# A change to a kernel

A Trainium2 kernel in raw Bass. Each change is traced through the code before it is run; then its result is given, and at the end why.

## The inputs

From the reference program:

~~~python
D_MODEL = 2048
BATCH = 1
SEQ = 256
DEPTH = 2
HEAD_DIM = 128
N_MIX_HEADS = D_MODEL // HEAD_DIM
A_HEADS = 3 * N_MIX_HEADS // 4
A_WIDTH = A_HEADS * HEAD_DIM
B_GROUPS = N_MIX_HEADS - A_HEADS
B_GROUP_DIM = HEAD_DIM
B_WIDTH = B_GROUPS * B_GROUP_DIM
EVEN_IN_WIDTH = 3 * A_WIDTH + B_WIDTH
DILATED_CONFIGS = ((128, 1), (512, 4), (2048, 16))
C_HEADS = D_MODEL // (2 * HEAD_DIM)
C_QK_WIDTH = C_HEADS * 2 * HEAD_DIM
C_V_DIM = 2 * HEAD_DIM
ODD_IN_WIDTH = 2 * C_QK_WIDTH + C_HEADS * C_V_DIM
D_FF = 4 * D_MODEL
NUM_BUCKETS = 32
MAX_DISTANCE = 1024
BIAS_HEADS = A_HEADS + C_HEADS
Q_BLOCK = 128
NORM_EPS = 1e-6
NEG_INF = -1e30
N_EVEN = (DEPTH + 1) // 2
N_ODD = DEPTH // 2
kernel_name = "hybrid_dilated_fourier_diffattn_encoder"
_drawn_inputs = setup_inputs
def setup_inputs(seed: int = 0) -> dict:
    key = jax.random.key(seed)
    ks = jax.random.split(key, 20)
    f32 = jnp.float32
    nrm = lambda k, shape, s: jax.random.normal(k, shape, f32) * s
    return {
        'x': nrm(ks[0], (BATCH, SEQ, D_MODEL), 1.0),
        'norm_mix_g': 1.0 + nrm(ks[1], (DEPTH, D_MODEL), 0.02),
        'norm_ffn_g': 1.0 + nrm(ks[2], (DEPTH, D_MODEL), 0.02),
        'norm_final_g': 1.0 + nrm(ks[3], (D_MODEL,), 0.02),
        'rel_bias_table': nrm(ks[4], (NUM_BUCKETS, BIAS_HEADS), 0.3),
        'w_in_even': nrm(ks[5], (N_EVEN, D_MODEL, EVEN_IN_WIDTH), D_MODEL ** -0.5),
        'w_fnet': nrm(ks[6], (N_EVEN, B_GROUPS, B_GROUP_DIM, B_GROUP_DIM), B_GROUP_DIM ** -0.5),
        'w_out_even': nrm(ks[7], (N_EVEN, D_MODEL, D_MODEL), D_MODEL ** -0.5),
        'w_qkv_odd': nrm(ks[8], (N_ODD, D_MODEL, ODD_IN_WIDTH), D_MODEL ** -0.5),
        'lambda_q1': nrm(ks[9], (N_ODD, HEAD_DIM), 0.1),
        'lambda_k1': nrm(ks[10], (N_ODD, HEAD_DIM), 0.1),
        'lambda_q2': nrm(ks[11], (N_ODD, HEAD_DIM), 0.1),
        'lambda_k2': nrm(ks[12], (N_ODD, HEAD_DIM), 0.1),
        'subln_g': 1.0 + nrm(ks[13], (N_ODD, C_V_DIM), 0.02),
        'w_out_odd': nrm(ks[14], (N_ODD, D_MODEL, D_MODEL), D_MODEL ** -0.5),
        'w_ff1': nrm(ks[15], (DEPTH, D_MODEL, D_FF), D_MODEL ** -0.5),
        'w_ff2': nrm(ks[16], (DEPTH, D_FF, D_MODEL), 0.5 * D_FF ** -0.5),
    }
def setup_inputs(seed=0):
    import zlib
    import numpy as np
    out = dict(_drawn_inputs(seed))
    spreads = {}
    factors = {'norm_mix_g': 3.287,
     'norm_ffn_g': 3.589,
     'norm_final_g': 8.68,
     'lambda_q1': 3.092,
     'subln_g': 35.814,
     'lambda_q2': 3.531}
    for name, (base, spread) in spreads.items():
        noise = np.random.default_rng([zlib.crc32(name.encode()), seed]).standard_normal(out[name].shape)
        drawn = base * np.exp(spread * noise) if base else spread * noise
        out[name] = __import__('jax').numpy.asarray(drawn.astype(out[name].dtype))
    for name, factor in factors.items():
        out[name] = (out[name] * factor).astype(out[name].dtype)
    return out
~~~

## The kernel

This version passes the check below. Parts that the changes do not touch are left out, as marked.

~~~python
from contextlib import ExitStack
import math
import numpy as np
import concourse.bass as bass
from concourse import mybir
F32 = mybir.dt.float32
F32R = mybir.dt.float32r
ALU = mybir.AluOpType
ACT = mybir.ActivationFunctionType
AX_X = mybir.AxisListType.X
P = 128
D = 2048
SEQ = 256
KT = D // P
QT = SEQ // P
A_HEADS, GROUPS, C_HEADS = 12, 4, 8
# ... lines 17 to 22 left out
LINE = 2 * SEQ
QUAD = 32
QUADS = P // QUAD
# ... lines 26 to 39 left out
VECTOR0, VECTOR1 = A_HEADS - 2, LEAN1
# ... lines 41 to 83 left out
def trunk(nc, first_x, x_fm, x_tok, opening, weights, final_gain, subln, lambdas, positions, w_fnet,
          channel_dft, position_dft, identity, out):
    ctx = ExitStack()
    with ctx:
# ... lines 88 to 91 left out
        def sem(name):
            return ctx.enter_context(nc.semaphore(name))
# ... lines 94 to 136 left out
        q_t = sb("q_t", [P, 2, SEQ], F32R)
        k_t = sb("k_t", [P, 2, SEQ], F32R)
        logits = sb("logits", [P, 2, QT, SEQ])
        probs = logits
        wf = logits[:, 1, :, :].rearrange("p t (g e) -> p (t g) e", e=P)
        ch_dft = logits[:, 0, :, 0:P]
        turned = logits[:].rearrange("p m t k -> p (m t) k")
        turned_blocks = logits[:].rearrange("p m t (a i r) -> p a (m t) i r", a=QT, i=QUADS)
        x_blocks = x[:].rearrange("p t (k j c) -> p t k j c", j=QUADS, c=QUAD)
        u_all = pos_dft[:, 1, :, :].rearrange("p t c -> p (t c)")
        u_t, u_middle = u_all[:, 0:SEQ], u_all[:, SEQ + 1:SEQ + 1 + P]
        u_fold = logits[:, 1, 1, :].rearrange("p (r t) -> p r t", r=2)
        mixed_fold = mixed[:, 0, :].rearrange("p (r e) -> p r e", r=2)
        row_max = sb("row_max", [P, 2, QT])
        neg_max = sb("neg_max", [P, 2, QT])
        row_sum = sb("row_sum", [P, 2, QT])
        row_inv = sb("row_inv", [P, 2, QT])
        lam_inv = sb("lam_inv", [P, QT])
        part0, o_norm = pos_dft[:, 0, :, :], pos_dft[:, 1, :, :]
        attn = sb("attn", [P, QT, SEQ])
        attn_t = sb("attn_t", [P, 2, QT, SEQ], F32R)
        hidden_tok = bias[:, C_HEADS:C_HEADS + 2, :, :].rearrange("p a t k -> p a (t k)")
        hidden_blocks = hidden_tok.rearrange("p t (k j c) -> p t k j c", j=QUADS, c=QUAD)
        turned_attn = sb("turned_attn", [P, 2 * SEQ])
        attn_blocks0 = attn[:].rearrange("p t k -> p (t k)")
        attn_blocks1, out_blocks, turned_out = (bias[:, C_HEADS + i, :, :].rearrange("p t k -> p (t k)") for i in range(3))
        o_sq = mixed
        o_stats = sb("o_stats", [P, 3, QT])
        o_sum, o_mean, o_inv = (o_stats[:, i, :] for i in range(3))
        acc = [pb(f"acc{i}", [P, 2 * SEQ]) for i in range(2)]
        ps_scores = [pb(f"ps_scores{i}", [P, QT, SEQ]) for i in range(2)]
        ps_attn_t = pb("ps_attn_t", [P, QT, SEQ])
        ps_v = pb("ps_v", [P, 2 * SEQ])
        ps_o = pb("ps_o", [P, 2 * SEQ])
        ps_aux = pb("ps_aux", [P, 2 * SEQ])
        scores_flat = [ps_scores[i][:].rearrange("p t k -> p (t k)") for i in range(2)]
        attn_flat = ps_attn_t[:].rearrange("p t k -> p (t k)")
        v_banks = ((ps_v[:], scores_flat[1]), (ps_aux[:], ps_v[:]))
        out_banks = ((ps_v[:], acc[0][:]), (scores_flat[0], scores_flat[1])) * 2
        ffn_banks = ((scores_flat[0], scores_flat[1]), (ps_v[:], acc[1][:])) * 2
# ... lines 177 to 184 stand in the diff
        tokens_landed = [sem(f"tokens_landed{t}") for t in range(QT)]
        open_hi, open_lo, open_used = sem("open_hi"), sem("open_lo"), sem("open_used")
        hi_ready, lo_ready = sem("hi_ready"), sem("lo_ready")
        w_used = sem("w_used")
        acc_free = sem("acc_free")
        copy_ready = sem("copy_ready")
        scaled = sem("scaled")
        up_first_done, rectified, squared = sem("up_first_done"), sem("rectified"), sem("squared")
        hidden_turned = sem("hidden_turned")
        mid_hi, mid_ready = sem("mid_hi"), sem("mid_ready")
        gx_hi, gx_ready = sem("gx_hi"), sem("gx_ready")
        first_rows_done, last_rows_done = sem("first_rows_done"), sem("last_rows_done")
        x_done, x_turned = sem("x_done"), sem("x_turned")
        x_folded, sums_ready = sem("x_folded"), sem("sums_ready")
        sq_done = sem("sq_done")
        mean_ready, inv_ready = sem("mean_ready"), sem("inv_ready")
        bcast_ready, rstd_ready = sem("bcast_ready"), sem("rstd_ready")
        v_first_done, v_hi_ready, v_split = sem("v_first_done"), sem("v_hi_ready"), sem("v_split")
        scores_ready, scores_read = sem("scores_ready"), sem("scores_read")
        max_done, neg_ready, exp_done = sem("max_done"), sem("neg_ready"), sem("exp_done")
# ... lines 205 to 212 stand in the diff
        u_steps, u_folded = sem("u_steps"), sem("u_folded")
        mix1_ready, mix_copied, mix2_ready = sem("mix1_ready"), sem("mix_copied"), sem("mix2_ready")
        small_landed, tab_landed, dft_landed = sem("small_landed"), sem("tab_landed"), sem("dft_landed")
        pos_landed = sem("pos_landed")
        ones_ready = sem("ones_ready")
        map_ready, map_copied = sem("map_ready"), sem("map_copied")
        line_ready, line_copied, line_stored = sem("line_ready"), sem("line_copied"), sem("line_stored")
        bias_first, bias_rest, bias_second = sem("bias_first"), sem("bias_rest"), sem("bias_second")
        lam_steps, lam_sum_ready, lam_exp_ready = sem("lam_steps"), sem("lam_sum_ready"), sem("lam_exp_ready")
        gain_row_landed, y_gained = sem("gain_row_landed"), sem("y_gained")
        y_ready, y_act_ready = sem("y_ready"), sem("y_act_ready")
        y_stored = sem("y_stored")
        def v_of(group):
            return v_second if group == 1 else v_tok
        def load_bias(eng, landed, line_head, first, last):
            for t in range(QT):
                src = bass.AP(bias_line.tensor, line_head * LINE + P * t, [[1, P], [LINE, last - first], [1, SEQ]])
                eng.dma_start(bias[:, first:last, t, :], src).then_inc(landed, 16)
        def store_rows(eng, t, lo, hi):
            eng.dma_start(out.rearrange("(t p) d -> p t d", p=P)[:, t, lo:hi], y[:, t, lo:hi]).then_inc(y_stored, 16)
        def columns(g):
            return slice(g * WIDE, (g + 1) * WIDE)
        def by_vector(n):
            return 0 < n <= VECTOR0 or A_HEADS <= n < A_HEADS + VECTOR1
        def vector_turns(n):
            return min(max(n - 1, 0), VECTOR0) + min(max(n - A_HEADS, 0), VECTOR1)
        def tensor_turns(n):
            return n - vector_turns(n)
        def attn_of(n):
            return probs[:, 0, :, :] if n < A_HEADS else attn[:]
        def blocks_out(flat):
            return flat.rearrange("p (j t a r) -> p t a j r", j=QUADS, t=QT, a=QT)
        def blocks_in(source):
            return source.rearrange("p t (a j c) -> p t a j c", a=QT, j=QUADS)
        def turned_tile(flat, j):
            return flat.rearrange("p (i t a r) -> p a t i r", i=QUADS, t=QT, a=QT)[:, j, :, :, :]
        def turned_rows(flat, kt):
            return turned_tile(flat, kt)[:, ::-1, ::-1, ::-1]
        def token_blocks(tile):
            return tile.rearrange("p (t i r) -> p t i r", t=QT, i=QUADS)
        def out_of(h, j):
            return turned_tile(turned_out, j) if h < VECTOR1 else attn_flat[:, j * SEQ:(j + 1) * SEQ]
        def head_out(tile, h):
            return token_blocks(tile) if h < VECTOR1 else tile
# ... lines 257 to 264 left out
                    sp.wait_ge(open_lo, RAW_SLOTS * (slot + 1))
                else:
                    sp.wait_ge(lo_ready, 2 * (u - RAW_SLOTS + 1) - N0 + 2 * o)
                sp.dma_start(raw[:, slot, :], weights[u - OPEN + o]).then_inc(raw_landed[slot], 16)
            for c, (lo, hi) in enumerate(CHUNKS):
                if c != 1:
                    sp.dma_start(raw_open[:, lo:hi, :], opening[:, lo:hi, :]).then_inc(open_landed[c], 16)
                if c:
                    sp.dma_start(x_first[:, lo:hi, :], x_fm[:, lo:hi, :]).then_inc(x_landed[c], 16)
            for u in range(OPEN, 7):
                load(u)
            sp.wait_ge(line_stored, 16)
            load_bias(sp, bias_first, 0, 0, BIAS_FIRST)
            for u in range(7, OPEN + 2 * RAW_SLOTS):
                load(u)
            sp.wait_ge(sq_done, SQUARES)
            load_bias(sp, bias_rest, BIAS_FIRST, BIAS_FIRST, A_HEADS)
            sp.wait_ge(sums_ready, 1)
            for t in range(QT):
                sp.dma_start(x[:, t, :], x_tok[:, t, :]).then_inc(tokens_landed[t], 16)
            with sp.Fori(2, UNITS // RAW_SLOTS - 1) as i:
                for s in range(RAW_SLOTS):
                    load(RAW_SLOTS + s, RAW_SLOTS * i)
            for i, rows in enumerate(Y_DVE):
                sp.wait_ge(y_ready, i + 1)
                store_rows(sp, *rows)
            sp.wait_ge(y_stored, 16 * len(Y_DVE + Y_ACT))
        @block.gpsimd
        def _(pool):
            pool.memset(ones[:], 1.0)
            pool.memset(token_parts[:, :, COL_GROUPS:], EPS)
            pool.memset(minus_half[:], -0.5).then_inc(ones_ready, 1)
            pool.wait_ge(open_lo, KT // 2)
            pool.dma_start(ident[:], identity).then_inc(small_landed, 16)
            pool.dma_start(lam_in[:], lambdas).then_inc(small_landed, 16)
            pool.dma_start(sub_gain_in[:], subln).then_inc(small_landed, 16)
            pool.wait_ge(open_lo, KT)
            pool.dma_start(wf[:], w_fnet.rearrange("g c e -> c g e")).then_inc(dft_landed, 16)
            pool.dma_start(ch_dft, channel_dft).then_inc(dft_landed, 16)
            pool.dma_start(pos_dft[:, 0, :, :], position_dft).then_inc(pos_landed, 16)
            pool.wait_ge(ones_ready, 1)
# ... lines 306 to 337 stand in the diff
                exchange_attn(n)
            token_inverse(N_FFN0)
            token_inverse(N_MIX1)
            for h in range(C_HEADS):
                if h < VECTOR1:
                    exchange_attn(A_HEADS + h)
                output_inverse(h)
                if h < VECTOR1:
                    exchange_output(h)
            token_inverse(N_FFN1)
            pool.wait_ge(hidden_turned, QUADS * 2 * UP_GROUPS)
            pool.dma_start(gain_row, bass.AP(final_gain.tensor, 0, [[0, P], [1, D]])).then_inc(gain_row_landed, 16)
            for t in range(QT):
                pool.wait_ge(mean_ready, N_FINAL + t + 1)
                pool.tensor_tensor(rstd_col[:, t:t + 1], mean_sq[:, t:t + 1], minus_half[:, t:t + 1], ALU.pow
                                   ).then_inc(inv_ready, 1)
        @block.scalar
        def _(act):
            def split_hi(n, o=0):
                u, part = n // 2, n % 2
                if part == 0:
                    act.wait_ge(raw_landed[u % RAW_SLOTS], 16 * (u // RAW_SLOTS) + 16 // RAW_SLOTS * o)
                if n >= N0 + RING:
                    act.wait_ge(w_used, n - RING + 1 - N0 + 2 * o)
                else:
                    act.wait_ge(open_used, OPEN_RING + 2 * (n - N0 + 1))
                act.activation(w_hi[:, n % RING, :], raw[:, u % RAW_SLOTS, part * HALF:(part + 1) * HALF],
                               ACT.Copy).then_inc(hi_ready, 1)
            def copy_cross(u, w, o=0, ow=0):
                act.wait_ge(w_used, 2 * u + 2 - N0 + 2 * o)
                act.wait_ge(acc_free, w + ow)
                act.activation(copied[:], acc[w % 2][:, SEQ:], ACT.Copy).then_inc(copy_ready, 1)
            def narrow(u, w, o=0, ow=0, before=(), first=(), second=()):
                for step in before:
                    step()
                split_hi(2 * u + 4, o)
                for step in first:
                    step()
                copy_cross(u, w, o, ow)
                split_hi(2 * u + 5, o)
# ... lines 378 to 390 left out
            def hi_gx(n, k, source):
                act.activation(gx[:, k, 0:SEQ], source, ACT.Copy, scale=gain[:, n, bass.ts(k, 1)]).then_inc(gx_hi, 1)
            def square_tokens(count, t, g):
                if count:
                    act.wait_ge(sq_done, count)
                act.activation(squares_out, x[:, t, columns(g)], ACT.Square, scale=1.0 / math.sqrt(D), accum_out=token_parts[:, t, g:g + 1]
                               ).then_inc(sq_done, 1)
            def squares(n, group, g):
                def step():
                    for t in range(QT):
                        act.wait_ge(x_done, QT * group + t + 1)
                        square_tokens(SQUARES * n + QT * g + t, t, g)
                return step
            def turned_hi(n, g):
                def step():
                    act.wait_ge(x_turned, QUADS * (groups_turned(n, g) + 1))
                    for j in range(TILES):
                        hi_gx(n, TILES * g + j, turned[:, j, :])
                return step
            def values_hi(layer, group, count):
                def step():
                    act.wait_ge(inv_ready, (N_MIX0, N_MIX1)[layer] + 1)
                    for t in range(QT):
                        if t == 0:
                            act.wait_ge(v_first_done, count + 1)
                        elif count == 0:
                            act.wait_ge(open_used, KT)
                        else:
                            act.wait_ge(w_used, values_end(layer, group))
                        act.activation(v_of(group)[:, 0, t, :], v_banks[layer][t], ACT.Copy,
                                       scale=rstd_col[:, t:t + 1]).then_inc(v_hi_ready, 1)
                return step
            def exps(m, s, heads_before):
                def step():
                    act.wait_ge(neg_ready, s + 1)
                    act.wait_ge(attn_ready, QT * heads_before)
                    for t in range(QT):
                        act.activation(probs[:, m, t, :], logits[:, m, t, :], ACT.Exp, bias=neg_max[:, m, t:t + 1],
                                       accum_out=row_sum[:, m, t:t + 1]).then_inc(exp_done, 1)
                return step
            def copy_attn(n):
# ... lines 432 to 438 stand in the diff
                    else:
                        act.wait_ge(pt_ready, tensor_turns(n) + 1)
                        act.activation(attn_t[:, 0, :, :], ps_attn_t[:, :, ::-1], ACT.Copy).then_inc(pt_copied, 1)
                return step
            act.dma_start(head[:], first_x).then_inc(x_landed[0], 16)
            act.dma_start(raw_open[:, 1:2, :], opening[:, 1:2, :]).then_inc(open_landed[1], 16)
            act.dma_start(table_rows[:, 0:LINE + HEADS], positions).then_inc(tab_landed, 16)
            act.wait_ge(ones_ready, 1)
            act.activation(first_act[:], ones[:, 0:1], ACT.Copy)
            def open_hi_part(k):
                if k in CHUNK_OF:
                    act.wait_ge(open_landed[CHUNK_OF[k]], 16)
                if k >= OPEN_RING:
                    act.wait_ge(open_used, k - OPEN_RING + 1)
                act.activation(hi_open[:, k % OPEN_RING, :], raw_open[:, k, :], ACT.Copy).then_inc(open_hi, 1)
            for k in range(KT):
                if k in CHUNK_OF and k:
                    act.wait_ge(x_landed[CHUNK_OF[k]], 16)
                if k:
                    act.wait_ge(gx_hi, k)
                    hi_gx(N_MIX0, k, x_first[:, k, :])
                open_hi_part(k)
                if k == 3:
                    act.wait_ge(line_ready, 1)
                    act.activation(line, scores_flat[0][0:HEADS, :], ACT.Copy).then_inc(line_copied, 1)
                    act.wait_ge(line_copied, 1)
                    act.dma_start(bias_line, line).then_inc(line_stored, 16)
            def feature_squares(b):
                if b == 0:
                    act.activation(x_squares[:, 0, 0:SEQ], summed, ACT.Square, scale=1.0 / math.sqrt(D)
                                   ).then_inc(sq_done, 1)
                k = max(4 * b, 1)
                act.activation(x_squares[:, b, (k - 4 * b) * SEQ:],
                               x_first[:, k:4 * b + 4, :].rearrange("p k c -> p (k c)"),
                               ACT.Square, scale=1.0 / math.sqrt(D)).then_inc(sq_done, QT if b else 1)
            feature_squares(0)
            split_hi(8)
            feature_squares(1)
            split_hi(9)
            feature_squares(2)
# ... lines 479 to 540 left out
            def rectify(J, u, oJ, o):
                def step():
                    act.wait_ge(inv_ready, (N_FFN0, N_FFN1)[J >= UP_GROUPS] + 1)
                    act.wait_ge(hidden_turned, QUADS * J + QUADS * oJ)
# ... lines 545 to 548 left out
                            act.wait_ge(w_used, 2 * u + 2 - N0 + 2 * o)
                        act.activation(hidden_tok[:, t, :], up_banks[J % COL_GROUPS][t], ACT.Relu,
                                       scale=rstd_col[:, t:t + 1]).then_inc(rectified, 1)
                    for t in range(QT):
                        act.wait_ge(rectified, QT * J + t + 1 + QT * oJ)
                        act.activation(hidden_tok[:, t, :], hidden_tok[:, t, :], ACT.Square).then_inc(squared, 1)
                return step
            def hi_hidden(J, g, oJ):
                def step():
                    act.wait_ge(hidden_turned, QUADS * (J + 1) + QUADS * oJ)
                    for j in range(0, TILES, 2):
                        f = TILES * g + j
                        act.activation(mid[:, f:f + 2, 0:SEQ], turned[:, j:j + 2, :], ACT.Copy).then_inc(mid_hi, 2)
                return step
            def up_group(J, u, g, m, n, o=0, oJ=0, om=0):
                start = [squares(n, groups_before(n) - 1, COL_GROUPS - 1)] if n is not None else []
                before = [turned_hi(n, COL_GROUPS - 1)] if n is not None else []
                if g:
                    before = [hi_hidden(J - 1, g - 1, oJ)]
                quarter(u, o, first=start)
                quarter(u + 1, o, first=before)
                quarter(u + 2, o)
                quarter(u + 3, o, first=[rectify(J, u + 3, oJ, o)])
            def down_group(u, G, g, J, m, o=0, oG=0, om=0):
                for q in range(4):
                    quarter(u + q, o, first=[hi_hidden(J, COL_GROUPS - 1, oG)] if (g, q) == (0, 1) else [])
            def last_hidden(J):
                return (none, dict(first=[hi_hidden(J, COL_GROUPS - 1, 0)]), none, none)
            feed_forward(act, 0, up_group, down_group)
            wide_stage(U_QKV1 - KT, G_OUT1 - COL_GROUPS, N_MIX1, last_hidden(UP_GROUPS - 1))
            def o_squares(h):
                def step():
                    act.wait_ge(o_ready, A_HEADS + h + 1)
                    if h:
                        act.wait_ge(osq_done, QT * h)
                    else:
                        act.wait_ge(sq_done, SQUARES * (N_MIX1 + 1))
                    for t in range(QT):
                        act.activation(o_sq[:, t, :], ps_o[:, t * SEQ:(t + 1) * SEQ], ACT.Square,
                                       accum_out=o_sum[:, t:t + 1]).then_inc(osq_done, 1)
                return step
# ... lines 590 to 596 stand in the diff
                        act.activation(head_out(mid[:, 2 * h + j, 0:SEQ], h), out_of(h, j), ACT.Copy,
                                       scale=sub_gain[:, j:j + 1]).then_inc(mid_hi, 1)
                return step
            quarter(U_QKV1, first=[squares(N_MIX1, G_OUT1 - 1, COL_GROUPS - 1)])
            quarter(U_QKV1 + 1, first=[turned_hi(N_MIX1, COL_GROUPS - 1)])
            quarter(U_QKV1 + 2)
            quarter(U_QKV1 + 3, second=[values_hi(1, 0, 3)])
            for h in range(C_HEADS):
                u, w, n, s = head1_unit(h), head1_narrow(h), A_HEADS + h, A_HEADS + 2 * h
                lean_before = h - 1 >= LEAN1
                last_values = [values_hi(1, VALUES_LAST, 3 + VALUES_LAST)] if h == LEAN1 else []
                if h == 0:
                    narrow(u, w)
                    narrow(u + 1, w + 1)
                    narrow(u + 2, w + 2, first=[exps(0, s, n)])
                elif not lean_before:
                    narrow(u, w)
                    narrow(u + 1, w + 1, first=[copy_attn(n - 1)])
                    narrow(u + 2, w + 2, first=[exps(0, s, n)])
                else:
                    narrow(u, w, first=[exps(1, s - 1, n - 1)])
                    narrow(u + 1, w + 1, second=[copy_attn(n - 1)])
                    narrow(u + 2, w + 2, first=[exps(0, s, n)])
                if lean_before:
                    narrow(u + 3, w + 3, before=[o_squares(h - 1)], second=[hi_att1(h - 2), hi_att1(h - 1)])
                elif h:
                    narrow(u + 3, w + 3, before=[o_squares(h - 1)], second=last_values)
                else:
                    narrow(u + 3, w + 3)
                if h < LEAN1:
                    last = h % V_HEADS1 == V_HEADS1 - 1
                    group_v = h // V_HEADS1 + 1
                    quarter(u + 4, first=[exps(1, s + 1, n)])
                    now = last and h < LEAN1 - 1
                    quarter(u + 5, second=([hi_att1(h - 1)] if h else []) +
                            ([values_hi(1, group_v, 3 + group_v)] if now else []))
            end = C_HEADS - 1
            wide_stage(U_OUT1, G_OUT1, N_FFN1,
                       (dict(first=[exps(1, A_HEADS + 2 * end + 1, HEADS - 1)]), dict(first=[copy_attn(HEADS - 1)]),
                        dict(before=[o_squares(end)], first=[hi_att1(end)]), none))
# ... lines 637 to 656 left out
        def _(dve):
# ... lines 658 to 689 left out
            def heads_part(w, dst, n, scale=1.0):
                def step():
# ... lines 692 to 697 left out
                    dve.tensor_copy(dst[:, 0, :], proj_full[:]).then_inc(qk_hi, 1)
                    dve.wait_ge(qk_hi, n + 1)
                    dve.tensor_tensor(dst[:, 1, :], proj_full[:], dst[:, 0, :].bitcast(F32), ALU.subtract
# ... lines 701 to 715 left out
            def lo_gx(n, k, source, hi_to):
                dve.wait_ge(gx_hi, KT * n + hi_to + 1)
                dve.scalar_tensor_tensor(gx[:, k, SEQ:], source, gain[:, n, bass.ts(k, 1)],
                                         gx[:, k, 0:SEQ].bitcast(F32), ALU.mult, ALU.subtract).then_inc(gx_ready, 1)
            def turned_lo(n, g):
                def step():
                    for j in range(TILES):
                        k = TILES * g + j
                        lo_gx(n, k, turned[:, j, :], k + 1 - j % 2)
                return step
            def turn_x(n, group, g, i):
                def step():
# ... lines 728 to 737 left out
                    for j in range(QUADS):
                        ins = dve.transpose(turned_blocks[j * QUAD:(j + 1) * QUAD, :, :, i, :],
                                            x_blocks[i * QUAD:(i + 1) * QUAD, :, TILES * g:TILES * (g + 1), j, :])
# ... lines 741 to 775 left out
            def score_rows(m, s, exps_before, head):
                def step():
# ... lines 778 to 780 left out
                    if 0 < s < A_HEADS:
                        if by_vector(s - 1):
                            dve.wait_ge(attn_blocked, vector_turns(s))
# ... lines 784 to 793 left out
            def lo_attn(n):
                def step():
                    dve.wait_ge(pt_copied, n + 1)
                    if by_vector(n):
                        for kt in range(QT):
                            ins = dve.tensor_tensor(token_blocks(attn_t[:, 1, kt, :]), turned_rows(turned_attn, kt),
# ... lines 800 to 810 left out
            dve.tensor_scalar(gx[:, 0, 0:SEQ], summed, gain[:, N_MIX0, 0:1], None, ALU.mult).then_inc(gx_hi, 1)
            for k in range(KT):
                lo_gx(N_MIX0, k, x_first[:, k, :] if k else summed, k)
                open_lo_part(k)
            dve.wait_ge(ones_ready, 1)
            dve.wait_ge(small_landed, 16 * 3)
            dve.tensor_tensor(lam_prod[:], lam_in[:, 0:4:2], lam_in[:, 1:4:2], ALU.mult).then_inc(lam_steps, 1)
            dve.tensor_scalar(sub_gain[:], sub_gain_in[:], 1.0 - LAMBDA_INIT, None, ALU.mult).then_inc(lam_steps, 1)
            def fold_squares(b, blocks, cols):
                dve.wait_ge(*blocks)
                dve.tensor_tensor(x_squares[:, 0, 0:cols], x_squares[:, 0, 0:cols], b, ALU.add).then_inc(x_folded, 1)
            split_lo(8)
            fold_squares(x_squares[:, 1, :], (sq_done, QT * 2), 4 * SEQ)
            split_lo(9)
            for b in range(2, KT // 4):
                dve.wait_ge(sq_done, QT * (b + 1))
                fold_squares(x_squares[:, b, :], (x_folded, b - 1), 4 * SEQ)
            fold_squares(x_squares[:, 0, 2 * SEQ:4 * SEQ], (x_folded, 3), 2 * SEQ)
            fold_squares(x_squares[:, 0, SEQ:2 * SEQ], (x_folded, 4), SEQ)
            split_lo(10)
            dve.wait_ge(sums_ready, 1)
            dve.tensor_scalar(mean_sq[:], ps_aux[:, SEQ:SEQ + QT], EPS, None, ALU.add).then_inc(mean_ready, 1)
            split_lo(11)
            def negative_lambda():
                dve.wait_ge(lam_exp_ready, 1)
                dve.tensor_tensor(lam_diff[:], lam_exp[:, 1:2], lam_exp[:, 0:1], ALU.subtract).then_inc(lam_steps, 1)
                dve.wait_ge(lam_steps, 3)
                dve.tensor_scalar(neg_lam[:], lam_diff[:], -LAMBDA_INIT, None, ALU.add).then_inc(lam_steps, 1)
            def normalise(h):
                def step():
                    dve.wait_ge(exp_done, QT * (h + 1))
                    if h:
                        dve.wait_ge(attn_ready, QT * h)
                    dve.reciprocal(row_inv[:, 0, :], row_sum[:, 0, :]).then_inc(soft_steps, 1)
                    dve.wait_ge(soft_steps, h + 1)
                    for t in range(QT):
                        dve.tensor_scalar(probs[:, 0, t, :], probs[:, 0, t, :], row_inv[:, 0, t:t + 1], None, ALU.mult
                                          ).then_inc(attn_ready, 1)
                return step
            def turn_attn(n):
                def step():
# ... lines 852 to 858 stand in the diff
            def lo_part(tile, source):
                def step():
                    dve.wait_ge(mid_hi, MADE0[tile] + 1)
                    dve.tensor_tensor(mid[:, tile, SEQ:], source, mid[:, tile, 0:SEQ].bitcast(F32),
                                      ALU.subtract).then_inc(mid_ready, 1)
                return step
            def lo_att0(h):
                return lo_part(h, ps_o[:, 0:SEQ])
            def lo_mix(g):
                return lo_part(A_HEADS + g, ps_aux[:, 0:SEQ])
            def clear_fold():
                dve.wait_ge(map_ready, 1)
                dve.memset(u_fold[:, 1, 0:1], 0.0).then_inc(u_steps, 1)
                dve.memset(u_all[:, SEQ:SEQ + 1 + P], 0.0).then_inc(u_steps, 1)
            q, k = q_t[:, :, ::-1], k_t[:]
            for h in range(A_HEADS):
                if h == 2:
                    clear_fold()
                u, w, g = head0_unit(h), head0_narrow(h), h - MIX_HEAD0
                to_q, to_k = heads_part(w, q, 2 * h, SCALE), heads_part(w + 1, k, 2 * h + 1)
                if h == 0:
                    narrow(u, w, to_q, before=[values_lo(0, 0, 0)], first=[token_rstd(N_MIX0)])
                    narrow(u + 1, w + 1, to_k)
                    dve.wait_ge(bias_first, 16 * QT)
                else:
                    narrow(u, w, to_q, second=([lo_att0(h - 2)] if h > 1 else []) +
                           ([negative_lambda] if h == 1 else []))
                    narrow(u + 1, w + 1, to_k, second=([lo_mix(g - 1)] if g > 0 else []) + [lo_attn(h - 1)])
                if h == BIAS_FIRST:
                    dve.wait_ge(bias_rest, 16 * QT)
                softmax = [score_rows(0, h, QT * h, h), normalise(h)] + ([turn_attn(h)] if by_vector(h) else [])
                if g >= 0:
                    narrow(u + 2, w + 2, fourier_part(w + 2, g), first=softmax)
                else:
                    last = h % V_HEADS0 == V_HEADS0 - 1
                    group = h // V_HEADS0 + 1
                    quarter(u + 2, first=softmax, second=[values_lo(0, group, group)] if last else [])
            def wide_stage(u0, g0, n, banks, last):
                for g in range(COL_GROUPS):
                    for q in range(4):
# ... lines 899 to 918 left out
            def turn_hidden(J, m, i, oJ=0, om=0):
                def step():
# ... lines 921 to 925 left out
                    for j in range(QUADS):
                        ins = dve.transpose(turned_blocks[j * QUAD:(j + 1) * QUAD, :, :, i, :],
                                            hidden_blocks[i * QUAD:(i + 1) * QUAD, :, :, j, :])
                    ins.then_inc(hidden_turned, 1)
                return step
            def lo_hidden(g, m, om=0):
                def step():
                    for j in range(0, TILES, 2):
                        f = TILES * g + j
                        dve.wait_ge(mid_hi, m + j + 2 + om)
                        dve.tensor_tensor(mid[:, f:f + 2, SEQ:], turned[:, j:j + 2, :],
# ... lines 937 to 961 left out
            def combine(h):
                def step():
# ... lines 964 to 968 left out
                    dve.tensor_scalar(lam_inv[:], row_inv[:, 1, :], neg_lam[:], None, ALU.mult
                                      ).then_inc(soft_steps, 1)
                    for t in range(QT):
                        dve.tensor_scalar(part0[:, t, :], probs[:, 0, t, :], row_inv[:, 0, t:t + 1], None, ALU.mult
                                          ).then_inc(soft_steps, 1)
                    dve.wait_ge(soft_steps, n + 4)
                    if h and by_vector(A_HEADS + h - 1):
                        dve.wait_ge(attn_blocked, vector_turns(A_HEADS + h))
                    else:
                        dve.wait_ge(pt_ready, tensor_turns(A_HEADS + h))
                    for t in range(QT):
                        dve.scalar_tensor_tensor(attn[:, t, :], probs[:, 1, t, :], lam_inv[:, t:t + 1],
                                                 part0[:, t, :], ALU.mult, ALU.add).then_inc(attn_ready, 1)
                return step
            def head_norm(h):
                def step():
                    dve.wait_ge(osq_done, QT * (h + 1))
                    dve.tensor_scalar(o_mean, o_sum, 1.0 / (2 * P), EPS, ALU.mult, ALU.add
                                      ).then_inc(omean_ready, 1)
                    dve.wait_ge(oinv_ready, h + 1)
                    if 0 < h <= VECTOR1:
                        dve.wait_ge(out_blocked, h)
                    elif h:
                        dve.wait_ge(ot_ready, h - VECTOR1)
                    for t in range(QT):
                        dve.tensor_scalar(o_norm[:, t, :], ps_o[:, t * SEQ:(t + 1) * SEQ], o_inv[:, t:t + 1], None,
                                          ALU.mult).then_inc(onorm_ready, 1)
                return step
            def lo_att1(h):
                def step():
                    dve.wait_ge(mid_hi, MID_ATT1 + 2 * (h + 1))
                    for j in range(2):
                        lo, hi = head_out(mid[:, 2 * h + j, SEQ:], h), head_out(mid[:, 2 * h + j, 0:SEQ], h).bitcast(F32)
                        source = out_of(h, j)
                        for part in range(QT) if h < VECTOR1 else (slice(0, SEQ),):
                            ins = dve.scalar_tensor_tensor(lo[:, part], source[:, part], sub_gain[:, j:j + 1], hi[:, part],
                                                           ALU.mult, ALU.subtract)
                        ins.then_inc(mid_ready, 1)
                return step
            def turn_output(h):
# ... lines 1009 to 1015 stand in the diff
                return score_rows(m, A_HEADS + 2 * h + m, QT * A_HEADS + 4 * h, h)
            end = norm_end(N_MIX1)
            quarter(U_QKV1, **end[0])
            quarter(U_QKV1 + 1, **end[1])
            quarter(U_QKV1 + 2)
            quarter(U_QKV1 + 3, second=[values_lo(1, 0, 3)])
            dve.wait_ge(bias_second, 16 * QT)
            dve.wait_ge(lam_steps, 4)
            for h in range(C_HEADS):
                u, w, n = head1_unit(h), head1_narrow(h), 2 * A_HEADS + 4 * h
                lean_before = h - 1 >= LEAN1
                to_qa, to_ka = heads_part(w, q, n, SCALE), heads_part(w + 1, k, n + 1)
                to_qb, to_kb = heads_part(w + 2, q, n + 2, SCALE), heads_part(w + 3, k, n + 3)
                last_values = [values_lo(1, VALUES_LAST, 3 + VALUES_LAST)] if h == LEAN1 else []
                if h == 0:
                    narrow(u, w, to_qa, first=[token_rstd(N_MIX1)])
                    narrow(u + 1, w + 1, to_ka)
                    narrow(u + 2, w + 2, to_qb, first=[scores1(0, h)])
                elif not lean_before:
                    narrow(u, w, to_qa)
                    narrow(u + 1, w + 1, to_ka, first=[lo_attn(A_HEADS + h - 1)])
                    narrow(u + 2, w + 2, to_qb, first=[scores1(0, h)])
                else:
                    narrow(u, w, to_qa, first=[scores1(1, h - 1), combine(h - 1)])
                    narrow(u + 1, w + 1, to_ka, second=[lo_attn(A_HEADS + h - 1)])
                    narrow(u + 2, w + 2, to_qb, first=[scores1(0, h)])
                if lean_before:
                    narrow(u + 3, w + 3, to_kb, before=[head_norm(h - 1)], second=[lo_att1(h - 2), lo_att1(h - 1)])
                elif h:
                    narrow(u + 3, w + 3, to_kb, before=[head_norm(h - 1)], second=[turn_output(h - 1)] + last_values)
                else:
                    narrow(u + 3, w + 3, to_kb)
                if h < LEAN1:
                    last = h % V_HEADS1 == V_HEADS1 - 1
                    group_v = h // V_HEADS1 + 1
                    quarter(u + 4, first=[scores1(1, h), combine(h), turn_attn(A_HEADS + h)])
                    quarter(u + 5, second=([lo_att1(h - 1)] if h else []) +
                            ([values_lo(1, group_v, 3 + group_v)] if last and h < LEAN1 - 1 else []))
            end = C_HEADS - 1
            wide_stage(U_OUT1, G_OUT1, N_FFN1, out_banks,
# ... lines 1056 to 1094 left out
        def _(pe):
# ... lines 1096 to 1177 left out
            def turn_attn(n):
                def step():
# ... lines 1180 to 1184 left out
                    elif n > A_HEADS + VECTOR1:
# ... lines 1186 to 1492 left out
    return onehot, a_head_row, channel, position, np.eye(P, dtype=np.float32)
def kernel(x, norm_mix_g, norm_ffn_g, norm_final_g, rel_bias_table, w_in_even, w_fnet, w_out_even, w_qkv_odd,
# ... lines 1495 to 1517 left out
    aps = {name: nc.dram_tensor(f"{name}_dram", a.shape, mybir.dt.from_np(a.dtype), kind="ExternalInput").ap()
           for name, a in arrays.items()}
    out = nc.dram_tensor("out_dram", (SEQ, D), F32, kind="ExternalOutput").ap()
# ... lines 1521 to 1523 left out
~~~

## The check

Each version is built for the chip and then run in the instruction-level simulator with its race detector on. The run must end, and the outputs must be finite and agree with the reference within bounds. A version can fail by a data race, a semaphore race, a deadlock, NaN or inf, wrong values, a read of memory that it has not written, or a refusal by the build. The simulator fills memory that was never written with NaN and refuses most reads of bytes that still belong to an earlier tile.

## Change 1, to the kernel above

~~~diff
--- before.py
+++ after.py
@@ -177,8 +177,6 @@
         up_banks = ((acc[0][:], attn_flat), (ps_o[:], ps_aux[:])) * 2
         spread_bank = (ps_aux[:], scores_flat[0])
         bias_line = nc.dram_tensor("bias_line", (HEADS, LINE), F32, kind="Internal").ap()
-        attn_store = nc.dram_tensor("attn_store", (P, 2 * SEQ), F32, kind="Internal").ap()
-        out_store = nc.dram_tensor("out_store", (P, 2 * SEQ), F32, kind="Internal").ap()
         raw_landed = [sem(f"raw_landed{i}") for i in range(RAW_SLOTS)]
         open_landed = [sem(f"open_landed{c}") for c in range(len(CHUNKS))]
         x_landed = [sem(f"x_landed{c}") for c in range(len(CHUNKS))]
@@ -205,8 +203,8 @@
         soft_steps, attn_ready = sem("soft_steps"), sem("attn_ready")
         qk_hi, qk_ready = sem("qk_hi"), sem("qk_ready")
         pt_ready, pt_copied, pt_split = sem("pt_ready"), sem("pt_copied"), sem("pt_split")
-        attn_blocked, attn_stored, attn_turned = sem("attn_blocked"), sem("attn_stored"), sem("attn_turned")
-        out_blocked, out_stored, out_turned = sem("out_blocked"), sem("out_stored"), sem("out_turned")
+        attn_blocked, attn_turned = sem("attn_blocked"), sem("attn_turned")
+        out_blocked, out_turned = sem("out_blocked"), sem("out_turned")
         o_ready = sem("o_ready")
         osq_done, omean_ready = sem("osq_done"), sem("omean_ready")
         oinv_ready, onorm_ready, ot_ready = sem("oinv_ready"), sem("onorm_ready"), sem("ot_ready")
@@ -306,32 +304,26 @@
             def token_inverse(n):
                 pool.wait_ge(mean_ready, n + 1)
                 pool.tensor_tensor(rstd_col[:], mean_sq[:], minus_half[:], ALU.pow).then_inc(inv_ready, 1)
-            def spread_quadrants(store, target, landed):
-                for j in range(QUADS):
-                    src = bass.AP(store.tensor, j * P, [[2 * SEQ, QUAD], [QUAD * 2 * SEQ, QUADS], [1, P]])
-                    dst = target[j * QUAD:(j + 1) * QUAD, :].rearrange("c (i f) -> c i f", i=QUADS)
-                    pool.dma_start(dst, src).then_inc(landed, 16)
+            def spread_quadrants(target, source, turned):
+                for i in range(QUADS):
+                    for j in range(QUADS):
+                        pool.tensor_copy(target[j * QUAD:(j + 1) * QUAD, i * P:(i + 1) * P],
+                                         source[i * QUAD:(i + 1) * QUAD, j * P:(j + 1) * P]).then_inc(turned, 1)
             def exchange_attn(n):
-                k = vector_turns(n)
-                pool.wait_ge(attn_blocked, k + 1)
-                if k:
-                    pool.wait_ge(attn_turned, 16 * QUADS * k)
-                pool.dma_start(attn_store, attn_blocks0 if n < A_HEADS else attn_blocks1).then_inc(attn_stored, 16)
-                pool.wait_ge(attn_stored, 16 * (k + 1))
+                pool.wait_ge(attn_blocked, vector_turns(n) + 1)
                 if n:
                     pool.wait_ge(pt_split, n)
-                spread_quadrants(attn_store, turned_attn, attn_turned)
+                spread_quadrants(turned_attn, attn_blocks0 if n < A_HEADS else attn_blocks1, attn_turned)
             def exchange_output(h):
                 pool.wait_ge(out_blocked, h + 1)
                 if h:
-                    pool.wait_ge(out_turned, 16 * QUADS * h)
-                pool.dma_start(out_store, out_blocks).then_inc(out_stored, 16)
-                pool.wait_ge(out_stored, 16 * (h + 1))
-                if h:
                     pool.wait_ge(mid_ready, MID_ATT1 + 2 * h)
-                spread_quadrants(out_store, turned_out, out_turned)
+                spread_quadrants(turned_out, out_blocks, out_turned)
             def output_inverse(h):
                 pool.wait_ge(omean_ready, h + 1)
+                pool.wait_ge(attn_turned, QUADS * QUADS * vector_turns(A_HEADS + h + 1))
+                if h:
+                    pool.wait_ge(out_turned, QUADS * QUADS * min(h, VECTOR1))
                 pool.tensor_tensor(o_inv, o_mean, minus_half[:], ALU.pow).then_inc(oinv_ready, 1)
             token_inverse(N_MIX0)
             for n in range(1, VECTOR0 + 1):
@@ -432,7 +424,7 @@
                 def step():
                     act.wait_ge(o_ready, n)
                     if by_vector(n):
-                        act.wait_ge(attn_turned, 16 * QUADS * (vector_turns(n) + 1))
+                        act.wait_ge(attn_turned, QUADS * QUADS * (vector_turns(n) + 1))
                         for kt in range(QT):
                             ins = act.activation(token_blocks(attn_t[:, 0, kt, :]), turned_rows(turned_attn, kt), ACT.Copy)
                         ins.then_inc(pt_copied, 1)
@@ -590,7 +582,7 @@
             def hi_att1(h):
                 def step():
                     if h < VECTOR1:
-                        act.wait_ge(out_turned, 16 * QUADS * (h + 1))
+                        act.wait_ge(out_turned, QUADS * QUADS * (h + 1))
                     else:
                         act.wait_ge(ot_ready, h - VECTOR1 + 1)
                     for j in range(2):
@@ -852,7 +844,7 @@
                     k = vector_turns(n)
                     dve.wait_ge(attn_ready, QT * (n + 1))
                     if k:
-                        dve.wait_ge(attn_stored, 16 * k)
+                        dve.wait_ge(attn_turned, QUADS * QUADS * k)
                     dve.transpose(blocks_out(attn_blocks0 if n < A_HEADS else attn_blocks1), blocks_in(attn_of(n))
                                   ).then_inc(attn_blocked, 1)
                 return step
@@ -1009,7 +1001,7 @@
                 def step():
                     dve.wait_ge(onorm_ready, QT * (h + 1))
                     if h:
-                        dve.wait_ge(out_stored, 16 * h)
+                        dve.wait_ge(out_turned, QUADS * QUADS * h)
                     dve.transpose(blocks_out(out_blocks), blocks_in(o_norm)).then_inc(out_blocked, 1)
                 return step
             def scores1(m, h):
~~~

### Trace

1. The diff, in order.
 - Hunk 1 drops the DRAM tensors `attn_store` and `out_store`.
 - Hunk 2 drops the semaphores `attn_stored` and `out_stored`.
 - Hunk 3 turns `spread_quadrants` into 16 Pool `tensor_copy` instructions, each +1 on `attn_turned` or `out_turned`. It removes the store, its waits and the own-semaphore waits from `exchange_attn` and `exchange_output`, and adds waits to `output_inverse`.
 - Hunks 4 and 5 change the ACT waits in `copy_attn` and `hi_att1` to `QUADS * QUADS * (...)`.
 - Hunks 6 and 7 make DVE `turn_attn` and `turn_output` wait on `attn_turned` and `out_turned` instead of the stored semaphores.

2. Do the copies move the same elements? The old source was `bass.AP(store.tensor, j * P, [[2 * SEQ, QUAD], [QUAD * 2 * SEQ, QUADS], [1, P]])`. Element (c, i, f) is therefore store[32i+c, 128j+f], landing at target[32j+c, 128i+f]. The new copy writes `target[j*QUAD:(j+1)*QUAD, i*P:(i+1)*P]` from `source[i*QUAD:(i+1)*QUAD, j*P:(j+1)*P]`.
 - i=0, j=0: target[0:32, 0:128] from source[0:32, 0:128].
 - i=1, j=2: target[64:96, 128:256] from source[32:64, 256:384].
 - i=3, j=3: target[96:128, 384:512] from source[96:128, 384:512].
 All 16 blocks are covered once, so the permutation is identical. `spread_quadrants(turned_attn, attn_blocks0 ...)` matches the new parameter order (target, source, turned).

3. Are the operands legal on Pool? `attn` and `turned_attn` are `sb` buffers, and `attn_blocks1`, `out_blocks` and `turned_out` are slices of `bias`. None is a `pb` bank, so the rule in the Trainium skill's GPSIMD Engine Reference that Pool has no PSUM access is kept. Each operand is 32 partitions by 128 elements, step 1, starting at 0, 32, 64 or 96. No dtype is given for `attn` or `turned_attn`, exactly as for `logits`; both sides of a copy have the same default form, and `bias` is loaded from the F32 `bias_line` by ACT/SP DMA, where a cast is not allowed. Input and output start in different quadrants in 12 of 16 copies. DVE `transpose` in `turn_x` has such a shift; whether Pool's copy also takes it is not settled by that line. The skill describes core k serving its own 16 partitions and gives no rule on a shifted output for `tensor_copy`. This stays as residual doubt, on H or F.

4. Does any Pool instruction read what another Q7 core just wrote? The GPSIMD page warns that consecutive Pool instructions are no barrier between cores. The copies read only `attn_blocks0`, `attn_blocks1` or `out_blocks`, all written by DVE `transpose(...).then_inc(attn_blocked, 1)` or `out_blocked`. They write disjoint blocks of the target. The following `output_inverse` reads `o_mean` and `minus_half`, neither a copy target. No such hazard appears within one exchange.

5. Counts on `attn_turned`. `vector_turns(1)` = 0, so the n=1 exchange brings it from 0 to 16 and ACT waits for 16*(0+1) = 16. At n=5, `vector_turns(5)` = 4, and ACT waits for 80 = five exchanges. At n=10 the count is 9 turns before, and ACT waits for 160. At n=12, `vector_turns(12)` = 10, ACT waits for 176. The increments come from one engine whose queue is FIFO. `out_turned` gives 16*(h+1) for `hi_att1(h)`, and the exchanges are h = 0 to VECTOR1-1. The counts agree.

6. Can the next exchange overwrite `turned_attn` under a reader, now that its own-semaphore wait is gone? `exchange_attn(n)` keeps `pool.wait_ge(pt_split, n)`. `lo_attn(n-1)` on DVE waits `pt_copied >= n`. ACT's increment of `pt_copied` for head n-1 comes after its two reads and after its wait on all 16 copies. The exact `pt_split` increment lies in left-out lines, but the wait itself is unchanged. The chain covers ACT reads, DVE reads and the previous Pool writes. For n=2: copies to 16, ACT reads, DVE subtracts, `pt_split` 2, then the second exchange writes.

7. The same question for `turned_out`. `exchange_output(h)` keeps `mid_ready >= MID_ATT1 + 2*h`, which `lo_att1(h-1)` reaches with its second j. That step waits for `mid_hi >= MID_ATT1 + 2*h`, produced by `hi_att1(h-1)`, which waited `out_turned >= 16*h`. Readers and earlier writers are both behind it.

8. Can DVE overwrite the source while Pool still copies? The old `attn_stored` guarded the store's read; now Pool reads the source until its 16th copy. `turn_attn(n)` waits `attn_turned >= 16*k`, with k the number of earlier turns, so n=2 waits for 16, n=3 for 32, n=10 for 144, and n=12 for 160. All copies are complete before the transpose. `turn_output(h)` waits `out_turned >= 16*h` likewise.

9. `attn` is also written by `combine(0)`. That buffer is `attn_blocks0`, last copied for n=10. DVE passed `lo_attn(10)` before, whose `pt_copied` needs ACT's wait for 160, so Pool has finished. For h = 1 to 6 `combine(h)` waits on `attn_blocked`, the transpose that reads `attn`, while Pool reads `attn_blocks1`, a different buffer; `combine(7)` waits on `pt_ready`.

10. `attn_blocks1` and `out_blocks` share bytes with `hidden_tok` (`bias[:, C_HEADS:C_HEADS + 2]`). ACT writes it in `rectify` for the second feed-forward. ACT itself earlier waited `attn_turned` and `out_turned` for every vector head, so the Pool reads are done. The bytes of `turned_out` at `bias[:, C_HEADS + 2]` are old layer-0 bias; its bias readers are DVE score steps of layer 0, long before `out_blocked` rises.

11. Do the stronger waits deadlock? DVE `turn_attn(h)` needs exchange h-1 complete. In layer 0, DVE runs `lo_attn(h-1)` in the second narrow, before the softmax list with `turn_attn(h)`, and it already needs that exchange. In layer 1, `lo_attn(A_HEADS + h - 1)` precedes quarter u+4. `turn_output(h-1)` in iteration h needs exchange h-2, and `lo_att1(h-2)` in the previous iteration's quarter u+5 already needed it. No new edge closes a cycle.

12. The new Pool waits: `output_inverse(0)` needs `attn_turned >= 16*vector_turns(13)` = 16*11 = 176. Ten exchanges in layer 0 plus `exchange_attn(12)`, just issued, give 176. For h=1 it needs 192 and `out_turned >= 16`, both from Pool instructions earlier in the queue. For h >= VECTOR1 both stop growing by the `min`, as do the exchanges. All are reachable.

13. Could a wait be met by wrong increments? The increments past 16k need a new `attn_blocked`, which DVE posts only after its own wait on 16k, and a `pt_split` that follows ACT's wait. Pool's own wait at `output_inverse` precedes the next exchange in program order. The `out_turned` waits behave the same way through `out_blocked` and `mid_ready`.

14. Neighbouring effects: Pool and DVE share an SBUF port pair, which the SBUF page describes as an exclusive lock. That delays work without changing values. The removed semaphores have no printed use left; left-out lines could hold one, but the waits printed are all converted.

15. Weighing: data mapping, counts, reuse of both targets and both sources, and progress all close. The riskiest new access is Pool's long read of `attn_blocks0`/`attn_blocks1` against the next DVE transpose, closed by `dve.wait_ge(attn_turned, QUADS * QUADS * k)`. The remaining doubt is the quadrant shift on a Pool copy. The forecast is a pass.

Verdict before the run: it passes the check (chance of passing: 85 in 100).

### Result

The version passed the check. It also gave the right result on a Trainium2 chip.

## Why change 1 passed

A near version failed with a data race:

~~~text
RaceCondition: Serialization hazard (Pool instruction with Q7 core 0 reading SBUF partitions 32-47 then Pool instruction with Q7 core 2 reading SBUF partitions 32-47): the earlier instruction is Pool instruction #367 and engine Pool is only synchronized with Pool instructions through #359 when the current instruction issues; two Q7 cores both reading, or both writing, the same 16 SBUF partitions at the same time can corrupt data and hang the Pool engine (seen on trn2 hardware). Make the Pool engine wait for the earlier instruction's completion before it issues the current one.
Earlier instruction:
[cut]
~~~

From that version to this one:

~~~diff
--- before.py
+++ after.py
@@ -322,4 +322,7 @@
             def output_inverse(h):
                 pool.wait_ge(omean_ready, h + 1)
+                pool.wait_ge(attn_turned, QUADS * QUADS * vector_turns(A_HEADS + h + 1))
+                if h:
+                    pool.wait_ge(out_turned, QUADS * QUADS * min(h, VECTOR1))
                 pool.tensor_tensor(o_inv, o_mean, minus_half[:], ALU.pow).then_inc(oinv_ready, 1)
             token_inverse(N_MIX0)
~~~

The easiest break is between Pool copies on 32 partitions and a following full-width `pool.tensor_tensor(o_inv, o_mean, ...)`. By the settled rule, Q7 cores are counted from the operand's start partition. A copy with i=1 reads `source[32:64, ...]`, so core 0 reads partitions 32-47. The 128-partition operands `o_mean` and `minus_half` have core 2 read the same partitions. The message supplies the hazard: two cores must not read, or write, the same 16 partitions at once, and Pool must wait for the earlier instruction. Reading different buffers does not help.

Within one exchange every copy spans 32 partitions at 0, 32, 64 or 96, so core 0 always takes the lower 16 of a quadrant and core 1 the upper 16.

The near version lacks the two added waits. Likely the pair is a copy of `exchange_output(LEAN1 - 1)` and `output_inverse(LEAN1)`. With `VECTOR1` equal to `LEAN1`, no further exchange follows. There `omean_ready` comes from DVE's `head_norm(LEAN1)`, which DVE runs before `lo_att1(LEAN1 - 1)` and which needs only ACT's `o_squares(LEAN1)`, run before `hi_att1(LEAN1 - 1)`, so in the printed lines nothing carries `out_turned` back to Pool. `pool.wait_ge(out_turned, QUADS * QUADS * min(h, VECTOR1))` does. For `token_inverse(N_FFN0)`, `mean_ready` follows DVE's `lo_attn`, whose `pt_copied` follows ACT's `attn_turned` wait.

The trace in hindsight. The counts recompute: `vector_turns(13)` is 11, so 176, and 12 of the 16 copies shift quadrant. Steps 5 to 8 soundly close data order around the exchanges, but the real risk was missed. Step 4 asks only whether one core reads what another wrote, and step 12 treats the waits in `output_inverse` only as possible deadlocks, never asking what they prevent. Step 15 then ranks the DVE transpose as riskiest. The result, simulator and chip, settles step 3's doubt: the copy with shifted start partitions builds and gives right values. Step 6 leans on the left-out `pt_split` increment, and step 14 on left-out lines having no use of the removed semaphores.

To carry over. When DMA moves are replaced by Pool copies on partition slices, map each operand's 16-partition blocks to Q7 cores from its start partition, and require a Pool wait that covers the earlier instruction, or an explicit Pool drain, before a later Pool instruction has another core read the same 16 partitions that the earlier one read, or write those that it wrote, even in another buffer.
